# A change to a kernel

A Trainium2 kernel in raw Bass. Each change is traced through the code before it is run; then its result is given, and at the end why.

## The inputs

From the reference program:

~~~python
D_MODEL = 2048
BATCH = 1
SEQ = 512
DEPTH = 1
HEAD_DIM = 64
ATTN_HEADS = 16
ATTN_KV_HEADS = 4
ATTN_GROUP = ATTN_HEADS // ATTN_KV_HEADS
ATTN_WIDTH = ATTN_HEADS * HEAD_DIM
KV_WIDTH = ATTN_KV_HEADS * HEAD_DIM
WINDOW = 128
BLOCK = 128
RWKV_HEADS = 16
RWKV_HEAD_SIZE = 64
RWKV_WIDTH = RWKV_HEADS * RWKV_HEAD_SIZE
DECAY_RANK = 64
ICLR_RANK = 64
VRES_RANK = 32
GATE_RANK = 160
SHIFT_WIDTH = 3 * RWKV_WIDTH + DECAY_RANK + ICLR_RANK + GATE_RANK
FFN_HIDDEN = -(-8 * D_MODEL // (3 * 256)) * 256
IN_SPLITS = (ATTN_WIDTH, KV_WIDTH, KV_WIDTH, SHIFT_WIDTH, D_MODEL, D_MODEL)
N_IN = sum(IN_SPLITS)
NORM_EPS = 1e-5
LNX_EPS = 64e-5
kernel_name = 'hybrid_swa_sink_alibi_rwkv7_gated_swiglu'
_drawn_inputs = setup_inputs
def setup_inputs(seed: int = 0) -> dict:
    key = jax.random.key(seed)
    ks = jax.random.split(key, 32)
    L, D, C = DEPTH, D_MODEL, RWKV_WIDTH
    def nrm(k, shape, scale):
        return jax.random.normal(k, shape, jnp.float32) * scale
    def uni(k, shape, lo, hi):
        return jax.random.uniform(k, shape, jnp.float32, lo, hi)
    return {
        'x': nrm(ks[0], (BATCH, SEQ, D), 1.0),
        'norm_mix': 1.0 + nrm(ks[1], (L, D), 0.02),
        'norm_ffn': 1.0 + nrm(ks[2], (L, D), 0.02),
        'norm_final': 1.0 + nrm(ks[3], (D,), 0.02),
        'w_in': nrm(ks[4], (L, D, N_IN), D ** -0.5),
        'attn_sinks': nrm(ks[5], (L, ATTN_HEADS), 0.5),
        'tshift_mix': uni(ks[6], (L, SHIFT_WIDTH), 0.0, 1.0),
        'decay_up': nrm(ks[7], (L, DECAY_RANK, C), 0.1 * DECAY_RANK ** -0.5),
        'decay_bias': uni(ks[8], (L, C), -5.0, 1.0),
        'iclr_up': nrm(ks[9], (L, ICLR_RANK, C), 0.1 * ICLR_RANK ** -0.5),
        'iclr_bias': nrm(ks[10], (L, C), 0.1),
        'gate_up': nrm(ks[11], (L, GATE_RANK, C), GATE_RANK ** -0.5),
        'k_k': 0.85 + nrm(ks[12], (L, C), 0.05),
        'k_a': 1.0 + nrm(ks[13], (L, C), 0.05),
        'r_k': nrm(ks[14], (L, RWKV_HEADS, RWKV_HEAD_SIZE), 0.1),
        'lnx_w': 1.0 + nrm(ks[15], (L, C), 0.02),
        'lnx_b': nrm(ks[16], (L, C), 0.02),
        'vres_down': nrm(ks[17], (L - 1, D, VRES_RANK), D ** -0.5),
        'vres_mix': uni(ks[18], (L - 1, VRES_RANK), 0.0, 1.0),
        'vres_up': nrm(ks[19], (L - 1, VRES_RANK, C), VRES_RANK ** -0.5),
        'vres_bias': 1.0 + nrm(ks[20], (L - 1, C), 0.1),
        'w_branch_attn': nrm(ks[21], (L, ATTN_WIDTH, D), ATTN_WIDTH ** -0.5),
        'w_branch_rwkv': nrm(ks[22], (L, C, D), C ** -0.5),
        'w_out': nrm(ks[23], (L, D, D), D ** -0.5),
        'ffn_gate': nrm(ks[24], (L, D, FFN_HIDDEN), D ** -0.5),
        'ffn_up': nrm(ks[25], (L, D, FFN_HIDDEN), D ** -0.5),
        'ffn_down': nrm(ks[26], (L, FFN_HIDDEN, D), FFN_HIDDEN ** -0.5),
    }
def setup_inputs(seed=0):
    import zlib
    import numpy as np
    out = dict(_drawn_inputs(seed))
    spreads = {}
    factors = {'norm_mix': 4.288,
     'norm_ffn': 13.488,
     'norm_final': 25.405,
     'attn_sinks': 154.244,
     'decay_up': 22.786,
     'iclr_up': 4.41,
     'iclr_bias': 4.307,
     'k_k': 45.403,
     'k_a': 3.442,
     'lnx_w': 64.0,
     'lnx_b': 64.0}
    for name, (base, spread) in spreads.items():
        noise = np.random.default_rng([zlib.crc32(name.encode()), seed]).standard_normal(out[name].shape)
        drawn = base * np.exp(spread * noise) if base else spread * noise
        out[name] = __import__('jax').numpy.asarray(drawn.astype(out[name].dtype))
    for name, factor in factors.items():
        out[name] = (out[name] * factor).astype(out[name].dtype)
    return out
~~~

## The kernel

This version passes the check below. Parts that the changes do not touch are left out, as marked.

~~~python
import math
from contextlib import ExitStack
import numpy as np
import concourse.bass as bass
from concourse import mybir
P = 128
D_MODEL, T_SEQ = 2048, 512
KD = D_MODEL // P
HEADS, HD = 16, 64
KV_HEADS = 4
GROUP = HEADS // KV_HEADS
WIDTH = HEADS * HD
KV_WIDTH = KV_HEADS * HD
PAIRS = WIDTH // P
BLOCK = 128
NB = T_SEQ // BLOCK
CHUNK = 64
CHUNKS = T_SEQ // CHUNK
LEVELS = 5
HALF = P // 2
LAMBDA = math.exp(-0.5)
DECAY_RANK, ICLR_RANK, GATE_RANK = 64, 64, 160
FFN_HIDDEN = -(-8 * D_MODEL // (3 * 256)) * 256
GROUPS_F = 4
FG = FFN_HIDDEN // P // GROUPS_F
NORM_EPS, LNX_EPS = 1e-5, 64e-5
SLOT = KD * P
DSLOT = FG * P
STAGES = KV_HEADS // 2
ATT_TILES = 2 + GROUP
LOW0 = STAGES * ATT_TILES
N_LOW = 3
RW0 = LOW0 + N_LOW
RW_TILES = 7
# ... lines 35 to 37 left out
FGRP = 2 * FG + KD
C_MUK, C_MUR, C_MUV, C_DB, C_IB, C_KK, C_KA, C_RK, C_LW, C_LB = range(10)
NCST = 10
UNITS = 2 * NB
ATT_FILL = ({"scores": 6, "probs": 4, "out": 2, "first": 0}, {"first": 8, "scores": 2, "probs": 1, "out": 2})
# ... lines 43 to 45 left out
FILL = {"prep": 2, "tok": 2, "solve": 2, "level_a": 2, "level_b": 1, "rhs": 2, "u": 2, "state": 1,
# ... lines 47 to 49 left out
def index(i, per, off):
    return i * per + off, off % 2, i * (per // 2) + off // 2
def ffn_index(g, i, off):
    off += FFN0
    return g * FGRP + i * 2 + off, off % 2, g * (FGRP // 2) + i + off // 2
class Arena:
    def __init__(self, nc, at):
        self.nc, self.at = nc, at
    def __call__(self, name, shape, dt=mybir.dt.float32):
        size = int(np.prod(shape)) * (1 if dt == mybir.dt.uint8 else 4)
        t = self.nc.alloc_sbuf_tensor_at(name, [P] + list(shape), dt, offset=self.at)
        self.at += -(-size // 32) * 32
        return t
def build_layer(nc, xT, w_slots, w_ups, w_gu, w_down, norms, pair_cst, low_mu,
                sinks, consts, scan_lq, level_masks, att_cst, out):
    f32, f32r, u8 = mybir.dt.float32, mybir.dt.float32r, mybir.dt.uint8
    ALU, ACT = mybir.AluOpType, mybir.ActivationFunctionType
    AX = mybir.AxisListType.X
    MUL, ADD, SUB = ALU.mult, ALU.add, ALU.subtract
    V, A, PE = nc.vector, nc.scalar, nc.tensor
    gates_dram = nc.dram_tensor("gates_dram", (4 * PAIRS, P, T_SEQ), f32, kind="Internal").ap()
    y_dram = nc.dram_tensor("y_dram", (2 * PAIRS, P, T_SEQ), f32, kind="Internal").ap()
    x2_dram = nc.dram_tensor("x2_dram", (KD, P, T_SEQ), f32, kind="Internal").ap()
# ... lines 73 to 79 left out
    ident, ones, head_ones, head_mean, head_center = (cst[:, i, :] for i in range(5))
# ... lines 81 to 89 left out
    X = start("X", [KD, T_SEQ])
# ... lines 91 to 117 left out
    grow, csum, a_in, icl = (rw(n, [T_SEQ]) for n in ("grow", "csum", "a_in", "icl"))
# ... lines 119 to 121 left out
    zq = rw("zq", [NB, 2, P])
    lq = rw("lq", [2, NB, 3, P])
    Ln = rw("Ln", [2, NB, P])
    Y = rw("Y", [2, NB, P])
    masks_f32 = Y[:].rearrange("p e t n -> p (e t n)")[:, 0:P + LEVELS * HALF]
    Xi = rw("Xi", [2, NB, P])
    W1 = rw("W1", [2, NB, HALF])
    btok, ktok, vtk = (rw(n, [NB, P]) for n in ("btok", "ktok", "vtk"))
    lv, rhs, utok = (rw(n, [NB, P]) for n in ("lv", "rhs", "utok"))
    S, SA = rw("S", [P]), rw("SA", [P])
# ... lines 132 to 151 left out
    facc, fsq = fend("facc", [T_SEQ]), fend("fsq", [T_SEQ])
    assert ffn.at <= merged_end
    assert max(rw.at, att.at, early.at, late.at, fend.at) <= nc.sbuf_usable_end
    with ExitStack() as ctx:
        def sem(name):
            return ctx.enter_context(nc.semaphore(name))
        dense = [ctx.enter_context(nc.psum_tensor(f"dense{i}", [P, T_SEQ], f32)) for i in range(2)]
        R = [ctx.enter_context(nc.psum_tensor(f"work{i}", [P, T_SEQ], f32)) for i in range(6)]
        RA, RB = (R[3], R[5]), (R[4], R[0])
        raw_loaded = [sem(f"raw_loaded{s}") for s in range(2)]
        hi_ready, lo_ready = sem("hi_ready"), sem("lo_ready")
        tile_done = sem("tile_done")
        evacuated = sem("evacuated")
        cst_loaded, att_loaded, rw_loaded = sem("cst_loaded"), sem("att_loaded"), sem("rw_loaded")
        norms_loaded = sem("norms_loaded")
        x_loaded = [sem(f"x_loaded{g}") for g in range(KD // 2)]
        sq_ready, ss_done = sem("sq_ready"), sem("ss_done")
        sq_used = [sem("sq_used_even"), sem("sq_used_odd")]
        ms_ready, rms_ready = sem("ms_ready"), sem("rms_ready")
# ... lines 171 to 177 left out
        yatt_stored = sem("yatt_stored")
        ups_loaded = [sem(f"ups_loaded{s}") for s in range(2)]
        cp_ready, ups_done, up_read = sem("cp_ready"), sem("ups_done"), sem("up_read")
        cum_ready, exps_ready = sem("cum_ready"), sem("exps_ready")
        ksq_ready, kn_done, kn_read, kn_root = (
            sem("ksq_ready"), sem("kn_done"), sem("kn_read"), sem("kn_root"))
        prep_ready, bonus_done, bonus_read = sem("prep_ready"), sem("bonus_done"), sem("bonus_read")
        tok_done, tok_read, g_done, g_read = (
            sem("tok_done"), sem("tok_read"), sem("g_done"), sem("g_read"))
        ln_done, ln_read, lv_done, lv_read = (
            sem("ln_done"), sem("ln_read"), sem("lv_done"), sem("lv_read"))
        x_done, x_read, w1_done, w1_read = (
            sem("x_done"), sem("x_read"), sem("w1_done"), sem("w1_read"))
        p2_done, p2_seen, p2_read = sem("p2_done"), sem("p2_seen"), sem("p2_read")
        m1_done, rhs_ready, m2_done, u_ready = (
            sem("m1_done"), sem("rhs_ready"), sem("m2_done"), sem("u_ready"))
        m3_done, s_ready, sa_ready = sem("m3_done"), sem("s_ready"), sem("sa_ready")
        y_done, y_ready = sem("y_done"), sem("y_ready")
        cen_done, cen_read = sem("cen_done"), sem("cen_read")
# ... lines 197 to 208 left out
        x2_stored = [sem(f"x2_stored{s}") for s in range(2)]
        ss2_done, ms2_ready, rms2_ready, rstd_ready = (
            sem("ss2_done"), sem("ms2_ready"), sem("rms2_ready"), sem("rstd_ready"))
        resid_loaded = sem("resid_loaded")
        gate_n_ready, silu_ready, hid_ready, g_hi_ready, g_lo_ready = (
            sem("gate_n_ready"), sem("silu_ready"), sem("hid_ready"), sem("g_hi_ready"),
            sem("g_lo_ready"))
        fin_ready, fsq_ready, out_ready, out_stored = (
            sem("fin_ready"), sem("fsq_ready"), sem("out_ready"), sem("out_stored"))
        def by_block(ap):
            return ap.rearrange("p (t n) -> p t n", t=NB)
        def R_half(bank):
            return bank[:, 0:NB * HALF].rearrange("p (t n) -> p t n", t=NB)
        def second_halves(ap, level):
            dims = "p t" if len(ap.shape) == 3 else "p"
            split = ap.rearrange(f"{dims} (g two n) -> {dims} g two n", two=2, n=2 << level)
            return split[:, :, :, 1, :] if len(ap.shape) == 3 else split[:, :, 1, :]
        def wide(ap, n):
            return ap.unsqueeze(1).to_broadcast([P, n, ap.shape[-1]])
        def tile_of(buf, m):
            return buf[:, m, :] if isinstance(m, int) else buf[:, bass.ds(m, 1), :].rearrange(
                "p a n -> p (a n)")
        class Fill:
            def __init__(self, step, counts=FILL):
                self.pos, self.step, self.counts = 0, step, counts
            def __call__(self, place):
                for _ in range(self.counts[place]):
                    self.step(self.pos // KD, self.pos % KD)
                    self.pos += 1
        block = ctx.enter_context(nc.Block())
        @block.sync
        def _(sp):
            def load(ix, src=None, cols=SLOT):
                n, s, _ = ix
                src = w_slots[n] if src is None else src
                if not (isinstance(n, int) and n < 2):
                    sp.wait_ge(lo_ready, n - 1)
                sp.dma_start(raw[s][:, 0:cols], src).then_inc(raw_loaded[s], 16)
# ... lines 247 to 264 left out
            sp.dma_start(cp_all[:], pair_cst).then_inc(rw_loaded, 16)
            def load_pair(i, u, store=True):
                p = i * 2 + u
                sp.wait_ge(ups_done, p + 1)
                sp.dma_start(ups[u % 2][:], w_ups[p]).then_inc(ups_loaded[u % 2], 16)
                for j in range(RW_TILES):
                    load(index(i, 2 * RW_TILES, RW0 + 2 + u * RW_TILES + j))
                    if j == 0 and store:
                        sp.wait_ge(y_fin, p)
                        sp.dma_start(y_dram[p + PAIRS - 1], bonus[:]).then_inc(y_stored, 16)
# ... lines 275 to 312 left out
            def load_down(g):
                with sp.Fori(0, KD // 2) as i:
                    for u in range(2):
                        load(ffn_index(g, i, 2 * FG + u), w_down[g * KD + i * 2 + u], DSLOT)
# ... lines 317 to 340 left out
            def low_part(ix, cols=SLOT):
                n, s, _ = ix
                pool.wait_ge(hi_ready, n + 1)
                nc.gpsimd.tensor_tensor(wlo[s][:, 0:cols], raw[s][:, 0:cols],
                                        whi[s][:, 0:cols].bitcast(f32), SUB).then_inc(lo_ready, 1)
# ... lines 346 to 375 left out
        def _(act):
# ... lines 377 to 381 left out
            for s in range(2):
                act.sem_inc(gate_stored[s], 16)
                act.sem_inc(x2_stored[s], 16)
            def copy(dst, src, scale=1.0):
                return A.activation(dst, src, ACT.Copy, scale=scale)
            def split(ix, cols=SLOT):
                n, s, h = ix
                act.wait_ge(raw_loaded[s], h * 16 + 16)
                if not (isinstance(n, int) and n < 2):
                    act.wait_ge(tile_done, n - 1)
                copy(whi[s][:, 0:cols], raw[s][:, 0:cols]).then_inc(hi_ready, 1)
            act.wait_ge(norms_loaded, 16)
            def hi_part(k):
                act.wait_ge(x_loaded[k // 2], 16)
                copy(H_hi[:, k, :], X[:, k, :], norm_g[:, 0, k:k + 1]).then_inc(h_hi_ready, 1)
            def square(k):
                if k >= 4:
                    act.wait_ge(sq_used[k % 2], k // 2 - 1)
                A.activation(sq[k % 4][:], X[:, k, :], ACT.Square).then_inc(sq_ready, 1)
# ... lines 401 to 409 left out
            act.wait_ge(tile_done, 1)
            copy(kT[0][:, BLOCK:BLOCK + T_SEQ], dense[0][:]).then_inc(evacuated, 1)
            split(index(0, 2, 2))
            act.wait_ge(tile_done, 2)
            copy(vT[0][:], dense[1][:]).then_inc(evacuated, 1)
            act.wait_ge(ms_ready, 1)
            A.activation(rstd1[:], rstd1[:], ACT.Sqrt).then_inc(rms_ready, 1)
            for n in range(1, ATT_TILES):
                split(index(0, 2, n + 2))
            for g in range(STAGES):
                def next_tile(tile, k):
                    if k == KD - 1:
                        split(index(0, 2, FILL_TILE0[g] + tile + 2))
                fill = Fill(next_tile, ATT_FILL[g])
                def exps(w):
                    act.wait_ge(stats_ready, g * UNITS + w + 1)
                    for h in range(GROUP):
                        A.activation(probs[w % 2][:, h, :], probs[w % 2][:, h, :], ACT.Exp,
                                     bias=negmax[w % 2][:, h:h + 1],
                                     accum_out=rowsum[w % 2][:, h:h + 1])
                    A.activation(sinkexp[w % 2][:], sinkexp[w % 2][:], ACT.Exp).then_inc(exp_done, 1)
                act.wait_ge(vt_done, g + 1)
                act.wait_ge(zeroed, 2)
                copy(vtok[g][:, 1:NB + 1, :], by_block(R[0][:])).then_inc(vtok_ready, 1)
                exps(0)
                fill("first")
                for w in range(UNITS):
                    e, b = w // NB, w % NB
                    W = g * UNITS + w
# ... lines 439 to 441 left out
                    copy(pT[:, 0, :], R[5][:])
                    copy(pT[:, 1, :], R[0][:]).then_inc(pt_read, 1)
                    if w + 1 < UNITS:
                        exps(w + 1)
# ... lines 446 to 459 left out
            with act.Fori(0, PAIRS // 2) as i:
                for u in range(2):
                    p = i * 2 + u
                    c = cp[u]
                    def front_tile(j):
                        split(index(i, 2 * RW_TILES, RW0 + u * RW_TILES + j + 2))
                    def gate_step(tile, k):
                        if k < KD - 1:
                            return
                        n, s, _ = index(i, 2 * RW_TILES, RW0 + u * RW_TILES + 3 + tile)
                        split(index(i, 2 * RW_TILES, RW0 + u * RW_TILES + 3 + tile + 2))
                        act.wait_ge(evacuated, n + 3)
                        A.activation(gout[tile % 2][:], gout[tile % 2][:], ACT.Sigmoid
                                     ).then_inc(gate_ready, 1)
                        act.wait_ge(gate_ready, p * 4 + tile + 1)
                        act.dma_start(gates_dram[p * 4 + tile], gout[tile % 2][:]
                                      ).then_inc(gate_stored[tile % 2], 16)
# ... lines 477 to 480 left out
                    A.activation(grow[:], R[0][:], ACT.Sigmoid, bias=c[:, C_DB:C_DB + 1]
                                 ).then_inc(up_read, 1)
                    A.activation(icl[:], R[1][:], ACT.Sigmoid, bias=c[:, C_IB:C_IB + 1]
                                 ).then_inc(up_read, 1)
                    copy(gbuf[:], R[2][:]).then_inc(up_read, 1)
                    act.wait_ge(cum_ready, p + 1)
                    A.activation(a_in[:], csum[:], ACT.Exp, scale=-LAMBDA)
                    A.activation(zq[:, :, 0, :], zq[:, :, 0, :], ACT.Exp, scale=-LAMBDA)
                    A.activation(grow[:], csum[:], ACT.Exp, scale=LAMBDA).then_inc(exps_ready, 1)
                    front_tile(1)
                    act.wait_ge(kn_read, p + 1)
                    A.activation(tmp1[:], tmp1[:], ACT.Sqrt).then_inc(kn_root, 1)
                    front_tile(2)
                    fill("prep")
                    for bank, dst, count in ((R[1], btok, 1), (R[2], ktok, 2), (R[0], vtk, 3)):
                        act.wait_ge(tok_done, p * 3 + count)
                        copy(dst[:], by_block(bank[:])).then_inc(tok_read, 1)
                    fill("tok")
                    for e in range(2):
                        act.wait_ge(ln_done, p * 2 + e + 1)
                        copy(Ln[:, e], by_block(R[1 + e][:])).then_inc(ln_read, 1)
                    fill("solve")
                    act.wait_ge(lv_done, p + 1)
                    copy(lv[:], by_block(R[1][:])).then_inc(lv_read, 1)
                    for level in range(LEVELS):
                        for e in range(2):
                            act.wait_ge(x_done, p * (2 * LEVELS) + 2 * level + e + 1)
                            copy(Xi[:, e], by_block(RA[e][:])).then_inc(x_read, 1)
                            act.wait_ge(w1_done, p * (2 * LEVELS) + 2 * level + e + 1)
                            copy(W1[:, e], R_half(RB[e])).then_inc(w1_read, 1)
                        fill("level_a")
                        fill("level_b")
                    for n in range(CHUNKS):
                        t, lo = n // 2, CHUNK * (n % 2)
                        if n + 1 < CHUNKS:
                            end = n * CHUNK + CHUNK - 1
                            act.wait_ge(s_ready, p * CHUNKS + n + 1)
                            copy(SA[:], S[:], a_in[:, end:end + 1]).then_inc(sa_ready, 1)
                        act.wait_ge(m2_done, p * CHUNKS + n + 1)
                        copy(utok[lo:lo + CHUNK, t, :], R[3][lo:lo + CHUNK, 0:P]).then_inc(u_ready, 1)
                        if n:
                            fill("u")
# ... lines 523 to 526 left out
                    act.wait_ge(y_done, p + 1)
                    copy(csum[:], R[5][:]).then_inc(y_ready, 1)
                    fill("y")
                    act.wait_ge(cen_done, p + 1)
# ... lines 531 to 536 left out
            for k in range(KD - 1):
                act.wait_ge(ystage_loaded[k // 2], 16)
                copy(H_hi[:, k, :], ystage[:, k, :]).then_inc(yb_hi, 1)
            act.wait_ge(y_fin, PAIRS)
            copy(H_hi[:, KD - 1, :], bonus[:]).then_inc(yb_hi, 1)
            with act.Fori(0, KD // 2) as i:
                for u in range(2):
                    m = i * 2 + u
                    split(index(i, 2, MERGE0 + u + 2))
                    act.wait_ge(mrg_ready, m + 1)
                    copy(tile_of(M_hi, m), mrg[u][:]).then_inc(m_hi_ready, 1)
            with act.Fori(0, KD // 2) as i:
                for u in range(2):
# ... lines 550 to 554 left out
                    A.activation(sqx[:], x2[u][:], ACT.Square).then_inc(x2sq_ready, 1)
                    copy(tile_of(H_hi, m), x2[u][:], norm_g[:, 1, bass.ds(m, 1)]).then_inc(x2_hi, 1)
            act.wait_ge(ms2_ready, 1)
            A.activation(rstd[:], rstd[:], ACT.Sqrt).then_inc(rms2_ready, 1)
            def hidden(g, t, cols):
                for u in range(2):
                    if u == 1:
                        hn = g * FG + t
                        act.wait_ge(gate_n_ready, hn + 1)
                        A.activation(gate_s[:], gate_n[:], ACT.Silu).then_inc(silu_ready, 1)
                    split(ffn_index(g, t, u + 2), cols)
                    if u == 1:
                        act.wait_ge(hid_ready, hn + 1)
                        copy(tile_of(G_hi, t), hid[:]).then_inc(g_hi_ready, 1)
            def last_square(m):
                act.wait_ge(fin_ready, m + 1)
                act.wait_ge(acc_ready, m + KD + 1)
                A.activation(fsq[:], tile_of(resid, m), ACT.Square).then_inc(fsq_ready, 1)
            def hidden_tiles(g):
                with act.Fori(0, FG - 1) as t:
                    hidden(g, t, SLOT)
                hidden(g, FG - 1, DSLOT)
# ... lines 577 to 593 left out
        def _(dve):
# ... lines 595 to 597 left out
            def fence():
                V.drain()
# ... lines 600 to 628 left out
            def evacuate(dst, n, s):
                dve.wait_ge(tile_done, n + 1)
                V.tensor_tensor(dst, rstd1[:], dense[s][:], MUL).then_inc(evacuated, 1)
            def evacuate_qkv(g, j):
                n = g * ATT_TILES + j
                if j == 0:
                    evacuate(kT[g][:, BLOCK:BLOCK + T_SEQ], n, n % 2)
                elif j == 1:
                    evacuate(vT[g][:], n, n % 2)
                else:
                    dve.wait_ge(tile_done, n + 1)
                    V.scalar_tensor_tensor(qT[g][:, j - 2, :], dense[n % 2][:], HD ** -0.5, rstd1[:],
                                           MUL, MUL).then_inc(evacuated, 1)
            def shift(dst, mu, scratch=tmp1):
                fence()
                cur, prev = proj[:, 1:T_SEQ + 1], proj[:, 0:T_SEQ]
                V.tensor_tensor(scratch[:], prev, cur, SUB)
                fence()
                V.scalar_tensor_tensor(dst, scratch[:], mu, cur, MUL, ADD).then_inc(shifted, 1)
# ... lines 648 to 650 left out
            for g in range(STAGES):
                def next_tile(tile, k):
                    if k < KD - 1:
                        return
                    if g + 1 < STAGES:
                        evacuate_qkv(g + 1, tile)
                    else:
                        evacuate(proj[:, 1:T_SEQ + 1], LOW0 + tile, tile % 2)
                        shift(low[tile][:], lowmu[:, tile:tile + 1])
                fill = Fill(next_tile, ATT_FILL[g])
                def stats(w):
                    e, b = w // NB, w % NB
                    W = g * UNITS + w
# ... lines 664 to 681 left out
                def normalise(w):
                    s = w % 2
                    dve.wait_ge(exp_done, g * UNITS + w + 1)
                    V.tensor_tensor(rowsum[s][:], rowsum[s][:], sinkexp[s][:], ADD)
                    fence()
                    V.reciprocal(rowinv[s][:], rowsum[s][:])
                    fence()
                    for h in range(GROUP):
                        last = V.tensor_scalar(probs[s][:, h, :], probs[s][:, h, :],
                                               rowinv[s][:, h:h + 1], None, MUL)
                    last.then_inc(probs_ready, 1)
# ... lines 693 to 705 left out
            with dve.Fori(0, PAIRS // 2) as i:
                for u in range(2):
# ... lines 708 to 712 left out
                    def gate_step(tile, k):
                        if k < KD - 1:
                            return
                        dve.wait_ge(gate_stored[tile % 2], (p * 2 + tile // 2) * 16 + 16)
                        evacuate(gout[tile % 2][:], n0 + 3 + tile, (s0 + 3 + tile) % 2)
# ... lines 718 to 729 left out
                    fence()
                    V.tensor_tensor(zn, by_block(csum[:]), by_block(grow[:]), SUB).then_inc(cum_ready, 1)
                    V.tensor_scalar(tmp2[:], icl[:], 1.0, col(C_KA), SUB, MUL)
                    fence()
# ... lines 734 to 748 left out
                    fence()
                    V.tensor_tensor(zn, zn, by_block(kkbuf[:]), MUL)
                    V.scalar_tensor_tensor(tmp1[:], icl[:], -1.0, kkbuf[:], MUL, MUL)
                    fence()
                    V.tensor_tensor(icl[:], tmp1[:], grow[:], MUL).then_inc(prep_ready, 1)
                    evacuate(proj[:, 1:T_SEQ + 1], n0 + 2, s0)
                    shift(vbuf[:], col(C_MUV))
                    V.tensor_copy(Y[:].rearrange("p e t n -> p (e t) n"), wide(ident, 2 * NB))
                    fence()
                    dve.wait_ge(bonus_done, p + 1)
                    dve.wait_ge(y_stored, p * 16 + 16)
                    V.tensor_tensor(bonus[:], vbuf[:], R[3][:], MUL).then_inc(bonus_read, 1)
                    fill("prep")
                    fill("tok")
                    for t in range(NB):
                        for e in range(2):
                            bank = ((R[3], R[4]), (R[5], R[0]))[e][t % 2]
                            dve.wait_ge(g_done, p * (2 * NB) + 2 * t + e + 1)
                            V.tensor_tensor(lq[:, e, t].rearrange("p a b -> p (a b)"),
                                            bank[:, P:4 * P], lq_mask, MUL)
                            V.copy_predicated(Y[:, e, t, :], masks[:, 0:P], bank[:, 0:P]
                                              ).then_inc(g_read, 1)
                    fill("solve")
                    for level in range(LEVELS):
                        fill("level_a")
                        for e in range(2):
                            dve.wait_ge(p2_done, p * (2 * LEVELS) + 2 * level + e + 1)
                            dve.sem_inc(p2_seen, 1)
                            mask = masks[:, P + level * HALF:P + (level + 1) * HALF]
                            V.copy_predicated(
                                second_halves(Y[:, e], level),
                                wide(mask, NB).rearrange("p t (g n) -> p t g n", n=2 << level),
                                R_half(RA[e]).rearrange("p t (g n) -> p t g n", n=2 << level)
                            ).then_inc(p2_read, 1)
                        fill("level_b")
                    V.memset(S[:], 0.0).then_inc(s_ready, 1)
                    for n in range(CHUNKS):
                        t, lo = n // 2, CHUNK * (n % 2)
                        dve.wait_ge(m1_done, p * CHUNKS + n + 1)
                        if n == 0:
                            dve.wait_ge(lv_read, p + 1)
                        V.tensor_tensor(rhs[lo:lo + CHUNK, t, :], lv[lo:lo + CHUNK, t, :],
                                        R[2][lo:lo + CHUNK, 0:P], ADD).then_inc(rhs_ready, 1)
                        if n:
                            fill("u")
# ... lines 794 to 837 left out
            with dve.Fori(0, KD // 2) as i:
                for u in range(2):
# ... lines 840 to 843 left out
                    dve.wait_ge(tile_done, m + OUT0 + 1)
                    V.tensor_tensor(x2[u][:], xin[u][:], bank[:], ADD).then_inc(bank_read, 1)
                    V.drain().then_inc(x2_ready, 1)
                    dve.wait_ge(x2sq_ready, m + 1)
# ... lines 848 to 872 left out
            def down_tile(g, i, u):
                n, s, _ = ffn_index(g, i, 2 * FG + u)
                m = i * 2 + u
                dve.wait_ge(tile_done, n + 1)
                V.tensor_tensor(tile_of(resid, m), tile_of(resid, m), dense[s][:], ADD
                                ).then_inc(bank_read, 1)
# ... lines 879 to 903 left out
        def _(pe):
            pe.sem_inc(pt_done, 2)
            pe.sem_inc(pv_done, 1)
            pe.sem_inc(ups_done, 2)
            def steps(s, bank, ks, first, last, hi=H_hi, lo=H_lo, w0=0):
                for k in ks:
                    wk = slice((k - w0) * P, (k - w0 + 1) * P)
                    PE.matmul(bank[:], whi[s][:, wk], hi[:, k, :], start=(k == first), stop=False)
                    PE.matmul(bank[:], whi[s][:, wk], lo[:, k, :], start=False, stop=False)
                    done = PE.matmul(bank[:], wlo[s][:, wk], hi[:, k, :], start=False, stop=(k == last))
                return done
            def front_tile(ix):
                n, s, _ = ix
                pe.wait_ge(lo_ready, n + 1)
                pe.wait_ge(evacuated, n + 1)
                steps(s, dense[s], range(KD), 0, KD - 1).then_inc(tile_done, 1)
# ... lines 920 to 939 left out
            for g in range(STAGES):
                def next_tile(tile, k):
                    n, s, _ = index(0, 2, FILL_TILE0[g] + tile)
                    if k == 0:
                        pe.wait_ge(lo_ready, n + 1)
                        pe.wait_ge(evacuated, n + 1)
                    done = steps(s, dense[s], [k], 0, KD - 1)
                    if k == KD - 1:
                        done.then_inc(tile_done, 1)
                fill = Fill(next_tile, ATT_FILL[g])
                def scores(w):
                    e, b = w // NB, w % NB
                    pe.wait_ge(pv_read, g * UNITS + w + 1)
                    rows = slice(e * HD, e * HD + HD)
                    for h in range(GROUP):
                        done = PE.matmul(
                            R[1 + 2 * (w % 2) + h // 2][:, (h % 2) * 2 * BLOCK:(h % 2 + 1) * 2 * BLOCK],
                            qT[g][rows, h, b * BLOCK:(b + 1) * BLOCK],
                            kT[g][rows, b * BLOCK:(b + 2) * BLOCK], start=True, stop=True)
                    done.then_inc(scores_done, 1)
# ... lines 960 to 966 left out
                for w in range(UNITS):
                    e, b = w // NB, w % NB
                    W = g * UNITS + w
# ... lines 970 to 990 left out
            with pe.Fori(0, PAIRS // 2) as i:
                for u in range(2):
                    p = i * 2 + u
                    heads = [slice(e * HD, e * HD + HD) for e in range(2)]
                    def tile_ix(j):
                        return index(i, 2 * RW_TILES, RW0 + u * RW_TILES + j)
                    def gate_step(tile, k):
                        n, s, _ = tile_ix(3 + tile)
                        if k == 0:
                            pe.wait_ge(lo_ready, n + 1)
                            pe.wait_ge(evacuated, n + 1)
                        done = steps(s, dense[s], [k], 0, KD - 1)
                        if k == KD - 1:
                            done.then_inc(tile_done, 1)
# ... lines 1005 to 1019 left out
                    pe.wait_ge(ksq_ready, p + 1)
                    PE.matmul(R[3][:], head_ones, tmp1[:], start=True, stop=True).then_inc(kn_done, 1)
                    front_tile(tile_ix(2))
                    fill("prep")
                    pe.wait_ge(prep_ready, p + 1)
                    PE.matmul(R[3][:], head_ones, tmp2[:], start=True, stop=True).then_inc(bonus_done, 1)
                    for bank, src in ((R[1], icl), (R[2], kap), (R[0], vbuf)):
                        if src is vbuf:
                            pe.wait_ge(shifted, p * 3 + N_LOW + 3)
                        for t in range(NB):
                            done = PE.transpose(bank[:, t * P:(t + 1) * P], src[:, t * P:(t + 1) * P],
                                                ident)
                        done.then_inc(tok_done, 1)
                    fill("tok")
                    pe.wait_ge(bonus_read, p + 1)
                    pe.wait_ge(tok_read, p * 3 + 3)
                    for t in range(NB):
                        for e in range(2):
                            w = 2 * t + e
                            bank = ((R[3], R[4]), (R[5], R[0]))[e][t % 2]
                            if w >= 4:
                                pe.wait_ge(g_read, p * (2 * NB) + w - 3)
                            tok = slice(t * P, (t + 1) * P)
                            both = zq[heads[e], t].rearrange("p a n -> p (a n)")
                            PE.matmul(bank[:, 0:2 * P], icl[heads[e], tok], both, start=True, stop=True)
                            PE.matmul(bank[:, 2 * P:4 * P], kap[heads[e], tok], both,
                                      start=True, stop=True).then_inc(g_done, 1)
                    for e in range(2):
                        for t in range(NB):
                            tok = slice(t * P, (t + 1) * P)
                            done = PE.matmul(R[1 + e][:, tok], zq[heads[e], t, 0, :], icl[heads[e], tok],
                                             start=True, stop=True)
                        done.then_inc(ln_done, 1)
                    fill("solve")
                    pe.wait_ge(g_read, (p + 1) * (2 * NB))
                    pe.wait_ge(ln_read, p * 2 + 2)
                    for t in range(NB):
                        for e in range(2):
                            done = PE.matmul(R[1][:, t * P + e * HD:t * P + e * HD + HD],
                                             lq[:, e, t, 1, :], vtk[:, t, heads[e]],
                                             start=True, stop=True)
                    done.then_inc(lv_done, 1)
                    for level in range(LEVELS):
                        done_l = p * (2 * LEVELS) + 2 * level
                        for e in range(2):
                            if level:
                                pe.wait_ge(p2_read, done_l - 2 + e + 1)
                            for t in range(NB):
                                done = PE.transpose(RA[e][:, t * P:(t + 1) * P], Y[:, e, t, :], ident)
                            done.then_inc(x_done, 1)
                            for t in range(NB):
                                done = PE.matmul(RB[e][:, t * HALF:(t + 1) * HALF], Ln[:, e, t, :],
                                                 second_halves(Y[:, e, t, :], level),
                                                 start=True, stop=True)
                            done.then_inc(w1_done, 1)
                        fill("level_a")
                        for e in range(2):
                            pe.wait_ge(x_read, done_l + e + 1)
                            pe.wait_ge(w1_read, done_l + e + 1)
                            for t in range(NB):
                                done = PE.matmul(RA[e][:, t * HALF:(t + 1) * HALF], Xi[:, e, t, :],
                                                 W1[:, e, t, :], start=True, stop=True)
                            done.then_inc(p2_done, 1)
                        fill("level_b")
                    pe.wait_ge(p2_read, (p + 1) * (2 * LEVELS))
                    for n in range(CHUNKS):
                        t, lo = n // 2, CHUNK * (n % 2)
                        here = slice(lo, lo + CHUNK)
                        pe.wait_ge(s_ready, p * CHUNKS + n + 1)
                        PE.matmul(R[2][here, 0:P], zq[:, t, 0, here], S[:], start=True, stop=True
                                  ).then_inc(m1_done, 1)
                        PE.matmul(R[5][:, t * P + lo:t * P + lo + CHUNK], S[:], zq[:, t, 1, here],
                                  start=(n % 2 == 0), stop=False, skip_group_check=True)
                        fill("rhs")
                        pe.wait_ge(rhs_ready, p * CHUNKS + n + 1)
                        for e in range(2):
                            done = PE.matmul(R[3][here, heads[e]], Y[:, e, t, here],
                                             rhs[:, t, heads[e]], start=True, stop=True)
                        done.then_inc(m2_done, 1)
                        fill("u")
                        pe.wait_ge(u_ready, p * CHUNKS + n + 1)
                        if n + 1 < CHUNKS:
                            PE.matmul(R[4][:, 0:P], btok[here, t, :], utok[here, t, :],
                                      start=True, stop=False)
                            PE.matmul(R[4][:, 0:P], ktok[here, t, :], vtk[here, t, :],
                                      start=False, stop=True).then_inc(m3_done, 1)
                        if n % 2:
                            for e in range(2):
# ... lines 1108 to 1116 left out
                    pe.wait_ge(y_ready, p + 1)
                    PE.matmul(R[0][:], head_center, csum[:], start=True, stop=True).then_inc(cen_done, 1)
                    fill("center")
                    pe.wait_ge(cen_read, p + 2)
                    PE.matmul(R[1][:], head_mean, tmp1[:], start=True, stop=True).then_inc(var_done, 1)
            pe.wait_ge(evacuated, MERGE0 + 2)
            pe.wait_ge(cen_read, PAIRS + 1)
# ... lines 1124 to 1127 left out
            def merge_steps(u, half, ks):
                lo_done, flag = ((attn_lo, attn_half), (rwkv_lo, tile_done))[half]
                for k in ks:
                    pe.wait_ge(lo_done, k + 1)
                    done = steps((MERGE0 + u) % 2, halves[u][half], [half * PAIRS + k],
                                 half * PAIRS, half * PAIRS + PAIRS - 1)
                    if k == PAIRS - 1:
                        done.then_inc(flag, 1)
# ... lines 1136 to 1140 left out
            with pe.Fori(1, KD // 2) as i:
                for u in range(2):
# ... lines 1143 to 1145 left out
                    for half, flag in ((0, attn_half), (1, tile_done)):
                        ks = range(half * PAIRS, (half + 1) * PAIRS)
                        steps(s, halves[u][half], ks, ks[0], ks[-1]).then_inc(flag, 1)
            def later_tile(ix, ks=KD, hi=H_hi, lo=H_lo):
                n, s, _ = ix
                pe.wait_ge(lo_ready, n + 1)
                pe.wait_ge(bank_read, n - OUT0 + 1)
                steps(s, dense[s], range(ks), 0, ks - 1, hi, lo).then_inc(tile_done, 1)
            def tile_as_ready(ix, ready, count, depth=KD, hi=H_hi, lo=H_lo):
                n, s, _ = ix
                pe.wait_ge(lo_ready, n + 1)
                pe.wait_ge(bank_read, n - OUT0 + 1)
                pe.wait_ge(ready, count - 1)
                steps(s, dense[s], range(depth - 1), 0, depth - 1, hi, lo)
                pe.wait_ge(ready, count)
                steps(s, dense[s], [depth - 1], 0, depth - 1, hi, lo).then_inc(tile_done, 1)
            tile_as_ready(index(0, 2, OUT0), m_lo_ready, KD, KD, M_hi, M_lo)
            later_tile(index(0, 2, OUT0 + 1), KD, M_hi, M_lo)
# ... lines 1164 to 1166 left out
            def down_tiles(g):
                tile_as_ready(ffn_index(g, 0, 2 * FG), g_lo_ready, g * FG + FG, FG, G_hi, G_lo)
                later_tile(ffn_index(g, 0, 2 * FG + 1), FG, G_hi, G_lo)
                with pe.Fori(1, KD // 2) as i:
                    for u in range(2):
                        later_tile(ffn_index(g, i, 2 * FG + u), FG, G_hi, G_lo)
            tile_as_ready(ffn_index(0, 0, 0), x2_lo, KD)
            PE.matmul(R[2][:], ones, sqacc[:], start=True, stop=True).then_inc(ss2_done, 1)
            later_tile(ffn_index(0, 0, 1))
            with pe.Fori(1, FG) as t:
# ... lines 1177 to 1184 left out
            pe.wait_ge(acc_ready, 2 * KD + 1)
            PE.matmul(R[2][:], ones, facc[:], start=True, stop=True).then_inc(ss2_done, 1)
def _tiles(w):
    k, n = w.shape
    return np.ascontiguousarray(w.reshape(k // P, P, n // P, P).transpose(2, 1, 0, 3)).reshape(n // P, P, k)
# ... lines 1190 to 1213 left out
def kernel(**inputs):
# ... lines 1215 to 1263 left out
    args = {n: nc.dram_tensor(n, v.shape, mybir.dt.from_np(v.dtype), kind="ExternalInput").ap()
            for n, v in arrays.items()}
    out = nc.dram_tensor("out", (KD, P, T_SEQ), mybir.dt.float32, kind="ExternalOutput").ap()
# ... lines 1267 to 1270 left out
~~~

## The check

Each version is built for the chip and then run in the instruction-level simulator with its race detector on. The run must end, and the outputs must be finite and agree with the reference within bounds. A version can fail by a data race, a semaphore race, a deadlock, NaN or inf, wrong values, a read of memory that it has not written, or a refusal by the build. The simulator fills memory that was never written with NaN and refuses most reads of bytes that still belong to an earlier tile.

## Change 1, to the kernel above

~~~diff
--- before.py
+++ after.py
@@ -184,6 +184,7 @@
         prep_ready, bonus_done, bonus_read = sem("prep_ready"), sem("bonus_done"), sem("bonus_read")
         tok_done, tok_read, g_done, g_read = (
             sem("tok_done"), sem("tok_read"), sem("g_done"), sem("g_read"))
+        l_read = sem("l_read")
         ln_done, ln_read, lv_done, lv_read = (
             sem("ln_done"), sem("ln_read"), sem("lv_done"), sem("lv_read"))
         x_done, x_read, w1_done, w1_read = (
@@ -215,6 +216,8 @@
             sem("g_lo_ready"))
         fin_ready, fsq_ready, out_ready, out_stored = (
             sem("fin_ready"), sem("fsq_ready"), sem("out_ready"), sem("out_stored"))
+        def g_bank(w):
+            return ((R[3], R[4]), (R[5], R[0]))[w % 2][w // 2 % 2]
         def by_block(ap):
             return ap.rearrange("p (t n) -> p t n", t=NB)
         def R_half(bank):
@@ -496,12 +499,15 @@
                         act.wait_ge(tok_done, p * 3 + count)
                         copy(dst[:], by_block(bank[:])).then_inc(tok_read, 1)
                     fill("tok")
+                    for w in range(2 * NB):
+                        act.wait_ge(g_done, p * (2 * NB) + w + 1)
+                        copy(Xi[:, w % 2, w // 2, :], g_bank(w)[:, 0:P]).then_inc(l_read, 1)
+                    fill("solve")
                     for e in range(2):
                         act.wait_ge(ln_done, p * 2 + e + 1)
                         copy(Ln[:, e], by_block(R[1 + e][:])).then_inc(ln_read, 1)
-                    fill("solve")
                     act.wait_ge(lv_done, p + 1)
-                    copy(lv[:], by_block(R[1][:])).then_inc(lv_read, 1)
+                    copy(lv[:], by_block(R[3][:])).then_inc(lv_read, 1)
                     for level in range(LEVELS):
                         for e in range(2):
                             act.wait_ge(x_done, p * (2 * LEVELS) + 2 * level + e + 1)
@@ -762,7 +768,7 @@
                     fill("tok")
                     for t in range(NB):
                         for e in range(2):
-                            bank = ((R[3], R[4]), (R[5], R[0]))[e][t % 2]
+                            bank = g_bank(2 * t + e)
                             dve.wait_ge(g_done, p * (2 * NB) + 2 * t + e + 1)
                             V.tensor_tensor(lq[:, e, t].rearrange("p a b -> p (a b)"),
                                             bank[:, P:4 * P], lq_mask, MUL)
@@ -1036,26 +1042,25 @@
                     for t in range(NB):
                         for e in range(2):
                             w = 2 * t + e
-                            bank = ((R[3], R[4]), (R[5], R[0]))[e][t % 2]
+                            bank = g_bank(w)
                             if w >= 4:
                                 pe.wait_ge(g_read, p * (2 * NB) + w - 3)
+                                pe.wait_ge(l_read, p * (2 * NB) + w - 3)
                             tok = slice(t * P, (t + 1) * P)
                             both = zq[heads[e], t].rearrange("p a n -> p (a n)")
                             PE.matmul(bank[:, 0:2 * P], icl[heads[e], tok], both, start=True, stop=True)
                             PE.matmul(bank[:, 2 * P:4 * P], kap[heads[e], tok], both,
                                       start=True, stop=True).then_inc(g_done, 1)
+                    fill("solve")
+                    pe.wait_ge(g_read, (p + 1) * (2 * NB))
+                    pe.wait_ge(l_read, (p + 1) * (2 * NB))
                     for e in range(2):
                         for t in range(NB):
-                            tok = slice(t * P, (t + 1) * P)
-                            done = PE.matmul(R[1 + e][:, tok], zq[heads[e], t, 0, :], icl[heads[e], tok],
-                                             start=True, stop=True)
+                            done = PE.transpose(R[1 + e][:, t * P:(t + 1) * P], Xi[:, e, t, :], ident)
                         done.then_inc(ln_done, 1)
-                    fill("solve")
-                    pe.wait_ge(g_read, (p + 1) * (2 * NB))
-                    pe.wait_ge(ln_read, p * 2 + 2)
                     for t in range(NB):
                         for e in range(2):
-                            done = PE.matmul(R[1][:, t * P + e * HD:t * P + e * HD + HD],
+                            done = PE.matmul(R[3][:, t * P + e * HD:t * P + e * HD + HD],
                                              lq[:, e, t, 1, :], vtk[:, t, heads[e]],
                                              start=True, stop=True)
                     done.then_inc(lv_done, 1)
@@ -1067,18 +1072,35 @@
                             for t in range(NB):
                                 done = PE.transpose(RA[e][:, t * P:(t + 1) * P], Y[:, e, t, :], ident)
                             done.then_inc(x_done, 1)
+                            if not level:
+                                pe.wait_ge(ln_read, p * 2 + e + 1)
                             for t in range(NB):
-                                done = PE.matmul(RB[e][:, t * HALF:(t + 1) * HALF], Ln[:, e, t, :],
-                                                 second_halves(Y[:, e, t, :], level),
-                                                 start=True, stop=True)
+                                if level < LEVELS - 1:
+                                    done = PE.matmul(RB[e][:, t * HALF:(t + 1) * HALF], Ln[:, e, t, :],
+                                                     second_halves(Y[:, e, t, :], level),
+                                                     start=True, stop=True)
+                                    continue
+                                for lo in (0, CHUNK):
+                                    mid, c0 = lo + CHUNK // 2, t * HALF + lo // 2
+                                    done = PE.matmul(RB[e][lo:mid, c0:c0 + CHUNK // 2],
+                                                     Ln[:, e, t, lo:mid],
+                                                     Y[:, e, t, mid:lo + CHUNK], start=True, stop=True)
                             done.then_inc(w1_done, 1)
                         fill("level_a")
                         for e in range(2):
                             pe.wait_ge(x_read, done_l + e + 1)
                             pe.wait_ge(w1_read, done_l + e + 1)
                             for t in range(NB):
-                                done = PE.matmul(RA[e][:, t * HALF:(t + 1) * HALF], Xi[:, e, t, :],
-                                                 W1[:, e, t, :], start=True, stop=True)
+                                if level < LEVELS - 1:
+                                    done = PE.matmul(RA[e][:, t * HALF:(t + 1) * HALF], Xi[:, e, t, :],
+                                                     W1[:, e, t, :], start=True, stop=True)
+                                    continue
+                                for lo in (0, CHUNK):
+                                    mid, c0 = lo + CHUNK // 2, t * HALF + lo // 2
+                                    done = PE.matmul(RA[e][lo:mid, c0:c0 + CHUNK // 2],
+                                                     Xi[:, e, t, lo:mid],
+                                                     W1[:, e, t, lo // 2:mid - lo // 2],
+                                                     start=True, stop=True)
                             done.then_inc(p2_done, 1)
                         fill("level_b")
                     pe.wait_ge(p2_read, (p + 1) * (2 * LEVELS))
~~~

### Trace

1. The hunks in order.
 - `l_read` is a new semaphore.
 - `g_bank(w)` is a new helper: `((R[3], R[4]), (R[5], R[0]))[w % 2][w // 2 % 2]`.
 - ACT adds eight copies from `g_bank(w)[:, 0:P]` to `Xi`, each incrementing `l_read`. `fill("solve")` moves ahead of the Ln copies, and `lv` is read from `R[3]` instead of `R[1]`.
 - DVE uses `g_bank(2 * t + e)` in the G loop.
 - PE adds an `l_read` wait for w >= 4 and moves `fill("solve")` ahead. It waits for all of `g_read` and `l_read`, then builds Ln by transposing `Xi` into R[1], R[2]. The lv matmuls go to `R[3]`. The wait `ln_read, p * 2 + 2` goes.
 - PE at level 0 gains `wait_ge(ln_read, p * 2 + e + 1)`. At level 4, W1 and p2 become 32-row matmuls.

2. Does `g_bank` name the old banks? With w = 2t+e, w % 2 = e and w // 2 % 2 = t % 2. For w = 0..7 the banks are R3, R5, R4, R0, R3, R5, R4, R0, as before. The reuse wait for w = 4 asks for `g_read` and `l_read` of p*8+1, which are the reads of w = 0; for w = 7 it asks for p*8+4, which are those of w = 3. Right on all three engines.

3. Is `Xi` free when ACT writes it early? Its last readers are the previous pair's level-4 p2 matmuls. ACT has since waited on `m2_done` and `y_done` of that pair, which PE signals later, and the Trainium skill (TensorE page) states that matmuls complete in program order. The level-0 `copy(Xi[:, e], ...)` follows `x_done`, which PE reaches only after its Ln transposes have read `Xi`. PE's full wait `l_read >= (p+1)*8` covers all eight writes. No hazard here.

4. Is Ln the same value? G's first 128 columns are icl^T zq0; the transpose is zq0^T icl, exactly what the removed matmul made. `g_bank(w)[:, 0:P]` is f32 of 128 by 128, and the transposes take f32 `ident`. R[1] and R[2] were freed by `tok_read, p * 3 + 3` before the G loop. Values agree.

5. ACT and DVE now share a bank. After `g_done` w+1, ACT reads `g_bank(w)[:, 0:P]` while DVE reads `bank[:, P:4 * P]` and then `bank[:, 0:P]` of the same bank on all quadrants. Each waits only for `g_done`, so nothing orders the two. The Trainium skill's PSUM page says ScalarE and VectorE reads of one bank and quadrant collide, reads against reads included. Whether the simulator reports two reads is not shown by the code, so this remains a possible bank conflict.

6. The new home of lv. PE writes `R[3][:, t * P + e * HD:...]` after all eight `g_read` and `l_read` have arrived, so R[3]'s G data from w = 4 has been consumed. `bonus_read` was waited earlier. The write itself is ordered, and it covers all 512 columns.

7. Who protects that lv data until ACT reads it? `RA, RB = (R[3], R[5]), (R[4], R[0])`, so `RA[0]` is R[3].
 - PE's order is: lv matmuls, `done.then_inc(lv_done, 1)`, then level 0, e = 0. There `if level:` is false, so no `p2_read` wait runs. The next instruction is `PE.transpose(RA[0][:, t * P:(t + 1) * P], Y[:, 0, t, :], ident)`, writing R[3] columns 0..511.
 - ACT's order is: two Ln copies after `ln_done`, then `act.wait_ge(lv_done, p + 1)` and `copy(lv[:], by_block(R[3][:]))`.
 Is there a PE wait on `lv_read` in between? The only printed wait on it in this stretch is DVE's `dve.wait_ge(lv_read, p + 1)` at n == 0. PE's new `ln_read` wait stands after `done.then_inc(x_done, 1)`, behind the transposes. Even if it stood before them, `ln_read` for e = 0 precedes the lv copy on ACT and would not cover it.
 For p = 0: PE raises `lv_done` to 1 and immediately overwrites R[3] with Y^T, while ACT's lv copy can start only after `lv_done` reaches 1. The printed lines in this stretch are contiguous, so no left-out wait can sit there. In the old text lv lay in R[1], which the level loop does not touch, so no such wait was needed. This is an unordered PE write against an ACT read of one bank: every pair meets it, and no schedule orders it.

8. Could DVE or the ACT queue order it indirectly? At that point PE waits for nothing that follows ACT's lv copy; its first later ACT-dependent wait is `ln_read`, then `x_read`, both after the write. The race therefore stays open.

9. W1 at level 0. `ln_read, p * 2 + e + 1` counts copies in e order, so Ln[:, e] is complete before its use. RB[0] = R[4] and RB[1] = R[0] were released by the full `g_read` and `l_read`. RA[1] = R[5] too. This closes.

10. Level 4 indices. `second_halves` with n = 32 selects columns 32..63 and 96..127; the new loop uses mid..lo+64 = 32..63 and 96..127, at c0 = t*64 and t*64+32. The column places match. Outputs start at partitions 0 and 64 with 32 rows, both on 32-boundaries, and K is 128. W1 slices are 0:32 and 32:64. The W1 copy also takes rows 32..63 and 96..127 and the off-diagonal blocks, which hold level-3 products in RB: written and finite. In p2 they meet Xi entries that should be zero, since before level 4 Y is block-diagonal by 32. RA rows outside lo:mid keep the transposed Y and should be masked off, if the level-4 mask covers only the first-half rows; the mask construction is left out. No fault seen in the printed lines.

11. Weighing. The overwrite of R[3] by the level-0 transposes, unordered against ACT's lv copy, is certain on every schedule and in every pair. The shared ACT and DVE reads of the G banks come earlier but are only a possible report, and belong to the same class. Wrong lv values would follow from the overwrite, but the race detector should meet the conflict first. The forecast is a data race on R[3].

Verdict before the run: it fails with a data race (chance of passing: 3 in 100).

### Result

The version failed with a data race.

~~~text
PsumBankConflict: PSUM bank conflict (core 0): Activation READ(work3) and the earlier DVE READ(work3) both use PSUM bank 5, partitions 0-31, and nothing orders them: the earlier instruction is DVE instruction #310 and engine Activation is only synchronized with DVE instructions through #308.
Prior Instruction I-2716 : DVE CopyPredicated out=[dt.float32@Y_120_set:[[1024, 128], [1, 128]]] in=[dt.uint8@masks_101_set:[[448, 128], [1, 128]], dt.float32@work3_set:[[512, 128], [1, 128]]]  update:S[g_read]++1
Current Instruction I-1221 : ACT Activation wait:S[g_done]>=R[Activation_tmp_1218] out=[dt.float32@Xi_121_set:[[1024, 128], [1, 128]]] in=[dt.float32@work3_set:[[512, 128], [1, 128]], 0, 1, 0] func=ActivationFunctionType.Copy  update:S[l_read]++1
~~~

## Trying a fix

Step 5 found it: `work3` is R[3], used at w = 0 and 4; #310 is DVE's `copy_predicated`, Activation's read the `Xi` copy waiting only for `g_done`. ACT must wait for that bank's `g_read`. Step 7's unprotected `lv` in R[3] needs PE to wait for `lv_read`.

~~~diff
--- before.py
+++ after.py
@@ -501,5 +501,5 @@
                     fill("tok")
                     for w in range(2 * NB):
-                        act.wait_ge(g_done, p * (2 * NB) + w + 1)
+                        act.wait_ge(g_read, p * (2 * NB) + w + 1)
                         copy(Xi[:, w % 2, w // 2, :], g_bank(w)[:, 0:P]).then_inc(l_read, 1)
                     fill("solve")
@@ -1065,4 +1065,5 @@
                                              start=True, stop=True)
                     done.then_inc(lv_done, 1)
+                    pe.wait_ge(lv_read, p + 1)
                     for level in range(LEVELS):
                         done_l = p * (2 * LEVELS) + 2 * level
~~~

DVE's last read of bank w raises `g_read` to p*8+w+1, so ACT reads after it; PE refills the bank only after `l_read`, which also orders DVE's next read. The `lv_read` wait holds the level-0 transposes. No cycle appears: DVE's G reads need no `l_read` of their own bank use, and the lv copy needs only counts raised earlier. The remaining risk is the 32-row level-4 matmuls with the left-out mask. Chance of passing: 86 in 100.

The patched version passed the check.

The run confirms the two waits together; neither was tested alone, and the patched version was not run on a chip. The patch cures the reported conflict and orders the `lv` copy before the level-0 transposes. It gives up some overlaps, among them ACT's G copy with DVE's reads of that bank, and PE's first transposes with the `Ln` and `lv` copies. Both `wait_ge(ln_read, p * 2 + e + 1)` and PE's per-bank `g_read` wait are now redundant.

## Why change 1 failed

The deciding rule is on the Trainium skill's PSUM page: two engines on one bank and quadrant at once collide, reads against reads included. Before the change DVE alone read the G products out of their banks, and `lv` lay in `R[1]`, which the level loop does not touch.

For `lv` in `R[3]` the rule is the plain one: a write to a bank must wait for the read of what it overwrites.

A run on the chip could go wrong if the accesses overlap: that page measured ScalarE-read with VectorE-read raising `PSUM_COLLISION` and mostly returning wrong data. This kernel was not run there.

The trace in hindsight. The forecast of a data race on `R[3]` was right, but its leading cause was not the reported one. Step 5 found the exact pair but held it to "a possible bank conflict" and doubted that the simulator reports two reads; the result settles that it does. Step 11 is false in "only a possible report": that conflict stopped the run, ahead of the `lv` overwrite it ranked first. Step 7's overwrite holds in the code, but no run shows it: the patched version closes it with the `lv_read` wait. Step 10 rested on the left-out mask; the patched version passed with the level-4 matmuls unchanged.

To carry over. When a change gives a second engine a copy out of a PSUM bank that another engine already reads, check that waits order the two reads, directly or through a chain, wherever they share a quadrant; a shared wait on the producer does not order them, and two reads of one bank and quadrant at the same time collide.
